# mLSTM and spatial gating block, then two hybrid attention, convolution, recurrence layers

A Trainium2 kernel in Tile, and a series of changes to it. Each change is traced through the code, then its result is given.

`block1` normalises 512 tokens and runs eight mLSTM heads and eight spatially gated heads. `out1` then projects the result. `block2` runs two layers, each combining windowed attention with meta tokens and sinks, a 31-tap convolution, a gated linear recurrence and an output projection. Weights arrive by DMA into `raw`, ScalarE rounds them to a float32r high part and a subtraction makes the low part, and `mm3` accumulates three matmul products in PSUM. Most activations live in the "big" tag of `NSLOT` slots, while PSUM has two "acc" tiles and four "sm" banks. The framework derives the semaphores from tile accesses, and a few `self.after` calls add scheduling edges.

## The inputs

The reference program's inputs, by name, type and shape:

~~~text
x: float32 [1, 512, 2048]
norm_w: float32 [2048]
w_in: float32 [2048, 14352]
conv_w: float32 [4, 2048]
conv_b: float32 [2048]
b_igate: float32 [8]
b_fgate: float32 [8]
mlstm_norm_w: float32 [2048]
sgu_norm_w: float32 [2048]
sgu_norm_b: float32 [2048]
w_spatial: float32 [8, 128, 128]
b_spatial: float32 [8, 128]
w_out: float32 [4096, 2048]
final_norm_w: float32 [2048]
meta_tokens_2: float32 [16, 2048]
ln_in_g_2: float32 [2048]
ln_in_b_2: float32 [2048]
w_in_2: float32 [2, 2048, 5120]
conv_dw_w_2: float32 [2, 31, 512]
conv_dw_b_2: float32 [2, 512]
conv_ln_g_2: float32 [2, 512]
conv_ln_b_2: float32 [2, 512]
conv_pw_w_2: float32 [2, 512, 512]
conv_pw_b_2: float32 [2, 512]
attn_sinks_2: float32 [2, 16]
lru_conv_w_2: float32 [2, 4, 512]
lru_conv_b_2: float32 [2, 512]
lru_wa_2: float32 [2, 8, 64, 64]
lru_ba_2: float32 [2, 512]
lru_wx_2: float32 [2, 8, 64, 64]
lru_bx_2: float32 [2, 512]
lru_lambda_2: float32 [2, 512]
w_out_2: float32 [2, 2048, 2048]
ln_post_g_2: float32 [2, 2048]
ln_post_b_2: float32 [2, 2048]
~~~

## The kernel

This version passes the check below. Parts that the changes do not touch are left out, as marked.

~~~python
import numpy as np
from contextlib import ExitStack
import concourse.bass as bass
import concourse.tile as tile
from concourse import mybir
from concourse._compat import with_exitstack
from concourse.masks import make_identity
F32 = mybir.dt.float32
F32R = mybir.dt.float32r
I32 = mybir.dt.int32
BF16 = mybir.dt.bfloat16
AF = mybir.ActivationFunctionType
ALU = mybir.AluOpType
AX = mybir.AxisListType
PSUM = bass.MemoryType.PSUM
DRAM = bass.MemoryType.DRAM
P = 128
D = 2048
KT = D // P
S = 512
NCH = S // P
NH = 8
NEG = -1e30
META = 16
L2 = S + META
SLOT = L2 + 2
HALF = L2 // 2
PO = 512 - HALF
NSLOT = 62
KB = P + META
VW = 258
ADD, SUB, MUL, MAXOP, MINOP = ALU.add, ALU.subtract, ALU.mult, ALU.max, ALU.min
class Ctx:
    pass
def copy_hi_lo(nc, hi, lo, src):
    a = nc.scalar.copy(hi, src)
    b = nc.vector.tensor_tensor(lo, src, hi.bitcast(F32), op=SUB)
    return a, b
def rsqrt_newton(nc, y, x, tmp, seed):
    nc.vector.tensor_scalar(seed, x.bitcast(I32), -0.5, 1597463007.0, MUL, ADD)
    cur = seed.bitcast(F32)
    for _ in range(3):
        nc.vector.scalar_tensor_tensor(tmp, cur, -0.5, cur, MUL, MUL)
        nc.vector.tensor_tensor(tmp, tmp, x, op=MUL)
        nc.vector.scalar_tensor_tensor(y, tmp, 1.5, cur, ADD, MUL)
        cur = y
def log1p_of_unit(nc, out, e, pool, shape, tag):
    d = pool.tile(shape, F32, tag=tag, name="l1d")
    t = pool.tile(shape, F32, tag=tag, name="l1t")
# ... lines 50 to 58 left out
class Net:
    def __init__(self, ctx, tc, a):
        self.ctx, self.tc, self.nc, self.a = ctx, tc, tc.nc, a
        nc = self.nc
        self.share, self.turn, self.third, self.wmore = False, 0, 0, None
        self.params, self.raw = {}, [None] * KT
        pool = lambda name, bufs, **k: ctx.enter_context(tc.tile_pool(name=name, bufs=bufs, **k))
        self.const = pool("const", 1)
        self.big = pool("big", NSLOT)
        self.wraw = pool("wraw", 3)
        self.whi = pool("whi", 2)
        self.wlo = pool("wlo", 2)
        self.tiny = pool("tiny", 2)
        self.pacc = pool("pacc", 2, space=PSUM)
        self.psm = pool("psm", 4, space=PSUM)
        self.dram = pool("dram", 1, space=DRAM)
        self.ident = self.const.tile([P, P], F32, name="ident")
        make_identity(nc, self.ident)
        self.ones = self.const.tile([P, P], F32, name="ones")
        nc.vector.memset(self.ones, 1.0)
    def slot(self, n=L2, dt=F32, name="slot"):
        return self.big.tile([P, n], dt, tag="big", name=name)
    def acc(self):
        return self.pacc.tile([P, 1024], F32, tag="acc", name="acc")
    def bank(self, name="sm"):
        return self.psm.tile([P, 512], F32, tag="sm", name=name)
    def after(self, ins, other):
        self.tc.add_manual_dep(ins.ins, other.ins.name, mybir.DependencyInfo(mybir.DependencyClass.NoSync, mybir.DependencyReason.DATA),
                               reason="slots in order")
    def weights(self, view, more=None):
        nc = self.nc
        n = view.shape[2]
        shape = [P, view.shape[1], n + (more.shape[2] if more is not None else 0)]
        raw = self.wraw.tile(shape, F32, tag="raw", name="raw")
        nc.sync.dma_start(raw[:, :, :n], view)
        if more is not None:
            nc.gpsimd.dma_start(raw[:, :, n:], more)
        whi, wlo = self.whi, self.wlo
        if self.wmore is not None:
            self.third = (self.third + 1) % 3
            if self.third == 0:
                whi = wlo = self.wmore
        hi = whi.tile(shape, F32R, tag="hi", name="whi")
        lo = wlo.tile(shape, F32R, tag="lo", name="wlo")
        nc.scalar.copy(hi, raw)
        self.turn = (self.turn + 1) % 2
        eng = nc.gpsimd if self.share and self.turn else nc.vector
        eng.tensor_tensor(lo, raw, hi.bitcast(F32), op=SUB)
        return hi, lo
    def mm3(self, outs, wh, wl, xh, xl, first, last):
        mm = self.nc.tensor.matmul
        for o, s in outs:
            mm(o, wh, xh[:, s], start=first, stop=False)
        for o, s in outs:
            mm(o, wh, xl[:, s], start=False, stop=False)
        for o, s in outs:
            mm(o, wl, xh[:, s], start=False, stop=last)
    def stack(self, name, parts, pool=None, rows=None):
        nc = self.nc
        n = sum(int(np.prod(p.shape)) // P for p in parts)
        if rows is None:
            rows = self.const.tile([P, P], F32, tag="stackrows", name=name + "_rows")
        at = 0
        for p in parts:
            k = int(np.prod(p.shape)) // P
            src = p
            if len(p.shape) == 2:
                src = p.rearrange("a b -> (a b)")
            nc.gpsimd.dma_start(rows[at:at + k, :], src.rearrange("(k p) -> k p", p=P))
            at += k
        ps = self.bank()
        nc.tensor.transpose(ps[:, :n], rows[:n, :], self.ident[:n, :n])
        out = (pool or self.const).tile([P, n], F32, name=name)
        nc.vector.tensor_copy(out, ps[:, :n])
        return out
    def bcast_rows(self, cols, n, ps):
        for c in range(n):
            self.nc.tensor.matmul(ps[:, c * P:(c + 1) * P], cols[:, c:c + 1].to_broadcast([P, P]), self.ident,
                                  start=True, stop=True)
        return ps[:, :n * P]
    def block1(self):
        nc, a, tc = self.nc, self.a, self.tc
        with ExitStack() as ctx:
            pool = lambda name, bufs, **k: ctx.enter_context(tc.tile_pool(name=name, bufs=bufs, **k))
            self.w2k = pool("w2k", 5)
            self.w4k = pool("w4k", 4)
            self.sm1 = pool("sm1", 2)
            self.cst1 = pool("cst1", 1)
            self.xT = self.dram.tile([KT, P, S], F32, name="xT")
            self.norm_w = self.stack("nw", [a["norm_w"]], rows=self.slot(P, name="rows"))
            self.cw = self.stack("prmcw", [a["conv_w"]], rows=self.slot(P, name="rows"))
            nc.vector.tensor_scalar(self.cw, self.cw, 0.5, None, MUL)
            self.load_x()
# ... lines 152 to 155 left out
            self.cb = self.const.tile([P, KT], F32, name="cb")
            nc.vector.tensor_scalar(self.cb, cb, 0.5, None, MUL)
            self.mw4 = self.const.tile([P, KT], F32, name="mw4")
# ... lines 159 to 164 left out
    def load_x(self):
        nc, a = self.nc, self.a
        x = a["x"].rearrange("o t d -> (o t) d")
        ss = self.cst1.tile([P, NCH, 4], F32, name="ss")
# ... lines 169 to 176 left out
        for j in range(4):
            xt = [xts[j, c] for c in range(NCH)]
            for c, t in enumerate(xt):
                junk = self.w2k.tile([P, S], F32, tag="w2k", name="junk")
# ... lines 181 to 197 left out
    def norm_x(self):
        nc = self.nc
        ms = self.cst1.tile([P, NCH], F32, name="ms")
        nc.vector.tensor_reduce(ms, self.ss, AX.X, ADD)
        nc.vector.tensor_scalar(ms, ms, 1.0 / D, 1e-6, MUL, ADD)
        r, tmp, seed = (self.cst1.tile([P, NCH], dt, name=n) for n, dt in (("r", F32), ("rt", F32), ("ri", I32)))
# ... lines 204 to 206 left out
        for k in range(KT):
            xs = self.w2k.tile([P, S], F32, tag="w2k", name="xs")
# ... lines 209 to 212 left out
    def proj1(self, col):
        w = self.a["w_in"][:, col:col + 256].rearrange("(k p) c -> p k c", p=P)
        ps = self.acc()
        for kc in range(KT // 4):
            wh, wl = self.ahead.pop(0) if self.ahead else self.weights(w[:, kc * 4:kc * 4 + 4, :])
            for k4 in range(4):
                k = kc * 4 + k4
                for j in range(2):
                    self.mm3([(ps[:, j * S:(j + 1) * S], slice(0, S))], wh[:, k4, j * P:(j + 1) * P],
                             wl[:, k4, j * P:(j + 1) * P], self.Xh[k], self.Xl[k], k == 0, k == KT - 1)
        return ps
# ... lines 224 to 246 left out
    def gates1(self, gs):
# ... lines 248 to 255 left out
        bi = c1.tile([NH, 1], F32, name="bi")
        bf = c1.tile([NH, 1], F32, name="bf")
        nc.gpsimd.dma_start(bi, a["b_igate"].rearrange("(h o) -> h o", o=1))
        nc.gpsimd.dma_start(bf, a["b_fgate"].rearrange("(h o) -> h o", o=1))
        tmp = lambda n: self.w2k.tile([NH, S], F32, tag="w2k", name=n)
# ... lines 261 to 275 left out
        m = c1.tile([NH, NCH + 1], F32, name="m")
        nc.vector.memset(m, 0.0)
        sf = c1.tile([NH, NCH], F32, name="sf")
        for c in range(NCH):
            s = slice(c * P, (c + 1) * P)
            L = slice((c + 1) * P - 1, (c + 1) * P)
# ... lines 282 to 295 left out
        self.ga = c1.tile([P, NCH, NH], F32, name="ga")
        nc.vector.tensor_copy(self.ga, pv[:, :, 0:NH])
        self.gx = c1.tile([P, 3, NCH, NH], F32, name="gx")
        for i in range(3):
            nc.scalar.activation(self.gx[:, i], pv[:, :, 32 * (i + 1):32 * (i + 1) + NH], AF.Exp)
        dg = c1.tile([NH, NH, NCH], F32, name="dg")
# ... lines 302 to 305 left out
        self.sfb = c1.tile([P, NH, NCH], F32, name="sfb")
# ... lines 307 to 309 left out
        self.negI = c1.tile([NH, NH], F32R, name="negI")
        nc.vector.tensor_scalar(self.negI, self.ident[:NH, :NH], -1.0, None, MUL)
        self.cmask = c1.tile([P, P], F32, name="cmask")
# ... lines 313 to 315 left out
    def conv_silu(self, ps, ch, scale, rb=None):
        nc = self.nc
        if rb is not None:
            t = self.w2k.tile([P, S], F32, tag="w2k", name="psr")
# ... lines 320 to 322 left out
        acc = self.w2k.tile([P, S], F32, tag="w2k", name="cacc")
# ... lines 324 to 333 left out
    def mlstm_all(self):
        nc = self.nc
        for pair in range(NH // 2):
# ... lines 337 to 345 left out
            for j in range(2):
                h = pair * 2 + j
                vps = self.proj1_tok(2048 + h * 256, 8192 if h == 0 else None)
                va = [self.w4k.tile([P, NCH, VW], F32R, tag="w4k", name=n) for n in ("vh", "vl")]
# ... lines 350 to 364 left out
                for i in range(2):
                    z = zps[:, i * S:(i + 1) * S]
                    th = self.w2k.tile([P, S], F32, tag="w2k", name="thz")
# ... lines 368 to 372 left out
    def mlstm_head(self, h, q, k, va, y):
        nc = self.nc
        mm = nc.tensor.matmul
        w2k = lambda n: self.w2k.tile([P, S], F32, tag="w2k", name=n)
# ... lines 377 to 386 left out
        E = w2k("E")
# ... lines 388 to 392 left out
        Eh, El = (self.w2k.tile([P, S], F32R, tag="w2k", name=n) for n in ("Eh", "El"))
# ... lines 394 to 397 left out
        kh, kl = (self.sm1.tile([P, NCH - 1, P], F32R, tag=n, name=n, bufs=1) for n in ("kh", "kl"))
# ... lines 399 to 402 left out
        num = self.w4k.tile([P, NCH, 257], F32, tag="w4k", name="num")
        vh, vl = va
        C = None
        for c in range(NCH):
# ... lines 407 to 410 left out
            else:
                ips = self.bank("ips")
                self.mm3([(ips[:, :VW], slice(0, VW))], qh[:, C4[c]], ql[:, C4[c]], *Cs, True, True)
                t2 = self.sm1.tile([P, 257], F32, tag="t2", name="t2")
                nc.scalar.activation(t2, ips[:, :257], AF.Copy, scale=self.gx[:, 0, c, h:h + 1])
                nc.vector.tensor_tensor(num[:, c], nps[:, :257], t2, op=ADD)
            if c < NCH - 1:
                dps = self.bank("dps")
                self.mm3([(dps[:, :VW], slice(0, VW))], kh[:, c], kl[:, c], vh[:, c], vl[:, c], True, True)
                Cn = self.sm1.tile([P, VW], F32, tag="C", name="C")
# ... lines 421 to 424 left out
                C = Cn
                Cs = [self.sm1.tile([P, VW], F32R, tag=n, name=n, bufs=1) for n in ("Ch", "Cl")]
                copy_hi_lo(nc, *Cs, C)
        t4 = lambda n, dt=F32: self.tiny.tile([P, NCH], dt, tag=n, name=n)
# ... lines 429 to 433 left out
        for c in range(NCH):
            junk = self.sm1.tile([P, 256], BF16, tag="junk", name="junk", bufs=1)
# ... lines 436 to 447 left out
    def sgu_all(self):
        nc, a = self.nc, self.a
        mm = nc.tensor.matmul
        for h in range(NH):
            ws = self.sm1.tile([P, P], F32, tag="ws", name="ws", bufs=1)
# ... lines 453 to 457 left out
            wsT = self.sm1.tile([P, P], F32, tag="wsT", name="wsT", bufs=1)
            nc.vector.tensor_scalar(wsT, wps[:, :P], 0.5, None, MUL)
            mm(wps[:, P:2 * P], self.ones, wsT, start=True, stop=True)
            bs = self.sm1.tile([P, P], F32, tag="bs", name="bs", bufs=1)
            nc.gpsimd.dma_start(bs, a["b_spatial"][h:h + 1, :].to_broadcast([P, P]))
            nc.vector.tensor_scalar(bs, bs, 0.5, None, MUL)
            add = self.sm1.tile([P, 2, P], F32, tag="add", name="add", bufs=1)
# ... lines 465 to 468 left out
            vg = self.w4k.tile([P, NCH, 256], F32, tag="w4k", name="vg")
            nc.scalar.activation(vg, vps, AF.Gelu_apprx_tanh)
            bn = self.tiny.tile([P, NCH, 6], F32, tag="bn", name="bn")
            mv = self.tiny.tile([P, NCH, 2], F32, tag="mv", name="mv")
            for c in range(NCH):
                nc.vector.bn_stats(bn[:, c], vg[:, c])
                nc.vector.bn_aggr(mv[:, c], bn[:, c])
            t4 = lambda n, dt=F32: self.tiny.tile([P, NCH], dt, tag=n, name=n)
            var, r = t4("ssq"), t4("r4")
            nc.vector.tensor_scalar(var, mv[:, :, 1], 1e-6, None, ADD)
            rsqrt_newton(nc, r, var, t4("t4"), t4("s4", I32))
            for c in range(NCH):
                nc.vector.tensor_scalar(vg[:, c], vg[:, c], mv[:, c, 0:1], r[:, c:c + 1], SUB, MUL)
            ups = self.proj1(8208 + h * 256)
            y = []
            for i in range(2):
                t = self.slot(S, name="yg")
                nc.scalar.activation(t, ups[:, i * S:(i + 1) * S], AF.Gelu_apprx_tanh)
                y.append(t)
            for i in range(2):
                sps = self.bank("svps")
                for c in range(NCH):
                    mm(sps[:, c * P:(c + 1) * P], vg[:, c, i * P:(i + 1) * P], wsT, start=True, stop=True)
                sv = self.w2k.tile([P, S], F32, tag="w2k", name="sv")
                nc.vector.scalar_tensor_tensor(
                    sv.rearrange("p (c t) -> p c t", c=NCH), sps.rearrange("p (c t) -> p c t", c=NCH),
                    self.sgw[:, 2 * h + i:2 * h + i + 1], add[:, i][:, None, :].to_broadcast([P, NCH, P]), MUL, ADD)
                nc.vector.tensor_tensor(y[i], y[i], sv, op=MUL)
            zps = self.proj1(12304 + h * 256)
            for i in range(2):
                z = zps[:, i * S:(i + 1) * S]
                th = self.w2k.tile([P, S], F32, tag="w2k", name="thz")
# ... lines 501 to 504 left out
    def out1(self):
# ... lines 506 to 509 left out
        CG = 4
        def split(k):
            yh, yl = self.slot(S, F32R, "yh"), self.slot(S, F32R, "yl")
            copy_hi_lo(nc, yh, yl, self.y[k])
            return yh, yl
        ahead = []
        for at in range(0, KT, CG):
            w = a["w_out"][:, at * P:(at + CG) * P].rearrange("(k p) c -> p k c", p=P)
            xrs = []
            for j in range(CG):
                xr = self.slot(S, name="xr")
                nc.sync.dma_start(xr, self.xT[at + j])
                xrs.append(xr)
            if at % (2 * CG):
                ps = [self.bank("ops") for _ in range(CG)]
            else:
                ps = [t[:, j * S:(j + 1) * S] for t in (self.acc(), self.acc()) for j in range(2)]
            final = at + CG == KT
            self.share = False
            for kc in range(KT):
                wh, wl = self.weights(w[:, 2 * kc:2 * kc + 2, :])
                for k2 in range(2):
                    k = 2 * kc + k2
                    yh, yl = ahead.pop(0) if ahead else split(k)
                    for j in range(CG):
                        cs = slice(j * P, (j + 1) * P)
                        self.mm3([(ps[j], slice(0, S))], wh[:, k2, cs], wl[:, k2, cs], yh, yl, k == 0, k == 2 * KT - 1)
                    if final and k % 2 and k // 2 < at:
                        self.raw_split(k // 2, zs[k // 2], self.lng, self.lnb, META)
            self.share = False
            ahead = [] if final else [split(k) for k in range(5)]
# ... lines 541 to 545 left out
            for j in range(CG):
# ... lines 547 to 559 left out
                sq, sq2 = (self.w2k.tile([P, S], F32, tag="w2k", name=n) for n in ("sq", "sq2"))
# ... lines 561 to 569 left out
        t = lambda nm, dt=F32: self.tiny.tile([P, n], dt, tag=nm, name=nm)
# ... lines 571 to 581 left out
        for row, col, meta in ((self.A, A, 1.0), (self.B, B, 0.0)):
            nc.gpsimd.memset(row[:, :META], meta)
            self.token_bcast(row[:, META:], col, self.chunks(0, S))
    def raw_split(self, i, z, g, b, t0):
        nc = self.nc
        h, lo = self.slot(SLOT, F32R, "rh"), self.slot(SLOT, F32R, "rl")
# ... lines 588 to 611 left out
    def taken(self, ps):
        t = self.slot(SLOT, name="xr")
        self.nc.scalar.copy(t, ps)
        return t
    def from_raw(self, t):
# ... lines 617 to 621 left out
        return x
    def chunks(self, t0, t1):
        return [(s, min(s + P, t1)) for s in range(t0, t1, P)]
    def token_sums(self, sums, chunks):
# ... lines 626 to 628 left out
        st = self.tiny.tile([P, m, n], F32, tag="st%d" % (m * n), name="st")
# ... lines 630 to 641 left out
    def variance(self, v, mean, meansq):
        nc = self.nc
        nc.vector.tensor_tensor(v, mean, mean, op=MUL)
        nc.vector.tensor_tensor(v, meansq, v, op=SUB)
        nc.vector.tensor_scalar(v, v, 0.0, None, MAXOP)
# ... lines 647 to 657 left out
    def meta_norm(self):
        nc, a = self.nc, self.a
        t = self.w4k.tile([META, D // 2], F32, tag="w4k", name="mt0")
        t2 = self.w4k.tile([META, D // 2], F32, tag="w4k", name="mt1")
        bn = self.tiny.tile([META, 4, 6], F32, tag="bn", name="mbn")
        mv = self.tiny.tile([META, 2], F32, tag="mv", name="mmv")
# ... lines 664 to 668 left out
        q = lambda nm, dt=F32: self.tiny.tile([META, 1], dt, tag=nm, name=nm)
# ... lines 670 to 678 left out
        self.meta = self.const.tile([P, KT, META], F32, name="meta")
        for k in range(KT):
            nc.vector.tensor_scalar(self.meta[:, k], ps[:, k * META:(k + 1) * META], self.lng[:, k:k + 1], None, MUL)
    def block2(self):
        nc, a, tc = self.nc, self.a, self.tc
        with ExitStack() as ctx:
            pool = lambda name, bufs, **k: ctx.enter_context(tc.tile_pool(name=name, bufs=bufs, **k))
            self.c2 = pool("c2", 1)
            self.w2 = pool("w2", 4)
            self.wmore = pool("wmore", 1)
            self.sp = pool("sp", 4)
            self.kp = pool("kp", 2)
            self.s2 = pool("s2", 2)
            c2 = self.c2
            self.cos = c2.tile([P, L2], F32, name="cos")
            self.sin = c2.tile([P, L2], F32, name="sin")
            nc.gpsimd.dma_start(self.cos, a["c_cos"])
            nc.gpsimd.dma_start(self.sin, a["c_sin"])
            self.band = c2.tile([P, 2, KB], F32, name="band")
# ... lines 698 to 702 left out
            self.mband = c2.tile([META, META], F32, name="mband")
# ... lines 704 to 706 left out
            self.own = c2.tile([P, NH], F32, name="own")
# ... lines 708 to 712 left out
            self.rep = c2.tile([META, NH, META], F32, name="rep")
            nc.vector.tensor_copy(self.rep, self.ident[:META, None, :META].to_broadcast([META, NH, META]))
            for l in range(2):
                self.layer(l, l == 1)
    def proj2(self, l, name, col, rows, xh, xl, t0=0, t1=L2, nc_=1):
        nk = rows // P
        w = self.a[name][l][:, col:col + nc_ * P].rearrange("(k p) c -> p k c", p=P)
# ... lines 720 to 737 left out
        return views[0] if nc_ == 1 else views
    def inproj2(self, l, col, t0=0):
        return self.proj2(l, "w_in_2", col, D, self.Hh, self.Hl, t0)
    def W2(self, name="w2"):
        return self.w2.tile([P, L2], F32, tag="w2", name=name)
    def layer_params(self, l):
        nc, a = self.nc, self.a
        A = lambda n: a[n + "_2"][l]
        pa = self.stack("dw%d" % l, [A("conv_dw_w")])
        nc.vector.tensor_scalar(pa, pa, 0.5, None, MUL)
        pb = self.stack("lp%d" % l, [A(n) for n in ("conv_dw_b", "conv_ln_g", "conv_ln_b", "conv_pw_b", "lru_conv_w",
                                              "lru_conv_b", "lru_ba", "lru_bx", "lru_lambda", "ln_post_g",
                                              "ln_post_b")])
        at = 0
        p = {"dw": pa.rearrange("p (j c) -> p j c", c=4)}
        for n, w in (("dwb", 4), ("clg", 4), ("clb", 4), ("pwb", 4), ("lcw", 16), ("lcb", 4), ("ba", 4), ("bx", 4),
                     ("lam", 4), ("pg", 16), ("pb", 16)):
            p[n] = pb[:, at:at + w]
            at += w
        t = lambda n, w: self.const.tile([P, w], F32, name="%s%d" % (n, l))
        nc.vector.tensor_scalar(pb[:, 4:16], pb[:, 4:16], 0.5, None, MUL)
        p["ban"] = t("ban", 4)
        nc.vector.tensor_scalar(p["ban"], p["ba"], -1.0, None, MUL)
        nc.vector.tensor_scalar(p["bx"], p["bx"], 0.5, None, MUL)
        q = lambda n: self.tiny.tile([P, 4], F32, tag=n, name=n)
        ab, e, lp = q("lab"), q("le"), q("llp")
        nc.scalar.activation(ab, p["lam"], AF.Abs)
        nc.scalar.activation(e, ab, AF.Exp, scale=-1.0)
        log1p_of_unit(nc, lp, e, self.tiny, [P, 4], "l1p")
        nc.vector.tensor_scalar(ab, p["lam"], -1.0, 0.0, MUL, MAXOP)
        nc.vector.tensor_tensor(lp, lp, ab, op=ADD)
        p["clp"], p["cln"] = t("clp", 4), t("cln", 4)
        nc.vector.tensor_scalar(p["clp"], lp, 4.0, None, MUL)
        nc.vector.tensor_scalar(p["cln"], lp, -4.0, None, MUL)
        p["sink"], p["sink8"] = t("sink", 16), t("sinkx", 16)
        nc.gpsimd.dma_start(p["sink"], a["attn_sinks_2"][l:l + 1, :].to_broadcast([P, 16]))
        nc.vector.tensor_scalar(p["sink8"], p["sink"], 8.0, None, MUL)
        self.params[l] = p
    def layer(self, l, last):
# ... lines 777 to 803 left out
        for g in range(2):
            self.keys(self.inproj2(l, 2560 + g * P))
            qs = []
            for i in range(4):
                qs.append(self.rotary(self.inproj2(l, 1536 + (4 * g + i) * P, t0), t0))
                if g == 0:
                    lx[i] = self.lru_tile(l, i, lx[i])
            if g == 0:
                self.lru_end(lx)
            self.attend(g, qs, last, self.conv_norm(cs, parts) if g else iter(()))
            if g == 0:
                cs = [self.conv31(i, self.inproj2(l, 512 + i * P), self.inproj2(l, i * P)) for i in range(4)]
        for i in (0, 1, 2, 3):
            gate(4 + i, 3072 + i * P)
        if not last:
            self.layer_params(1)
        for i in range(4):
            gate(12 + i, 4608 + i * P)
        for i in (4, 5, 6, 7):
            gate(4 + i, 3072 + i * P)
        self.pointwise(l, *parts, last)
        for i in range(4):
            gate(i, 1024 + i * P)
        self.share = False
        (self.out2_last if last else self.out2)(l)
    def gate(self, i, ps, t0):
        nc = self.nc
        th = self.W2("gth")[:, t0:L2]
        nc.scalar.activation(th, ps, AF.Tanh, scale=0.5)
        nc.vector.scalar_tensor_tensor(th, th, 1.0, ps, ADD, MUL)
        nc.gpsimd.tensor_tensor(self.y[i][:, t0:], self.y[i][:, t0:], th, op=MUL)
    def values(self, vs):
# ... lines 836 to 848 left out
        for g in range(2):
# ... lines 850 to 857 left out
            self.vmeta.append(t)
    def rotated(self, ps, t0):
        nc = self.nc
        t, sh = self.W2("rt")[:, t0:L2], self.W2("rs")[:, t0:L2]
        mask = [8 + i if i < 8 else i - 8 if i < 16 else i for i in range(32)]
        nc.vector.stream_shuffle(sh, ps, mask)
        nc.vector.tensor_tensor(t, ps, self.cos[:, t0:], op=MUL)
        nc.gpsimd.tensor_tensor(sh, sh, self.sin[:, t0:], op=MUL)
        return t, sh
    def rotary(self, ps, t0):
        t, sh = self.rotated(ps, t0)
        q = self.slot(name="q")
        self.nc.gpsimd.tensor_tensor(q[:, t0:], t, sh, op=ADD)
        return q
    def keys(self, ps):
        nc = self.nc
        t, sh = self.rotated(ps, 0)
        k, x = (self.kp.tile([P, NCH, KB], F32, tag="k", name=n) for n in ("k", "kx"))
        blocks, meta = (lambda v: v[:, META:].rearrange("p (n k) -> p n k", n=NCH),
                        lambda v: v[:, None, :META].to_broadcast([P, NCH, META]))
        nc.gpsimd.tensor_tensor(k[:, :, :P], blocks(t), blocks(sh), op=ADD)
        nc.gpsimd.tensor_tensor(k[:, :, P:], meta(t), meta(sh), op=ADD)
        for i in range(2):
            nc.scalar.copy(x[64 - 64 * i:128 - 64 * i], k[64 * i:64 * i + 64])
        self.k = [v.rearrange("p n k -> p (n k)") for v in (k, x)]
    def attend(self, g, qs, last, others):
        nc = self.nc
        mm = nc.tensor.matmul
        ys = [self.slot(name="yatt") for _ in range(4)]
        for n in ([] if last else [-1]) + list(range(NCH)):
            nq = META if n < 0 else P
            c0 = 0 if n < 0 else META + n * P
            ps = self.attend_meta(g, qs) if n < 0 else self.attend_block(g, qs, n)
            for p in range(4):
                (nc.vector.tensor_copy if p % 2 else nc.scalar.copy)(ys[p][:, c0:c0 + nq], ps[:, p * P:p * P + nq])
            if n >= 0:
                next(others, None)
        self.y[4 + 4 * g:8 + 4 * g] = ys
    def attend_meta(self, g, qs):
        nc = self.nc
        mm = nc.tensor.matmul
        t8 = lambda nm: self.s2.tile([P, NH], F32, tag=nm, name=nm)[:META]
        pm = self.s2.tile([P, NH, META], F32, tag="pm", name="pm", bufs=1)[:META]
        pss = [self.bank("smp") for _ in range(2)]
        for p in range(4):
            for i in range(2):
                h = slice(64 * i, 64 * i + 64)
                mm(pss[i][:META, p * META:(p + 1) * META], qs[p][h, :META], self.k[p // 2 ^ i][h, P:KB],
                   start=True, stop=True)
        pm2 = pm.rearrange("q (p i) k -> q p i k", i=2)
        for i in range(2):
            nc.vector.tensor_tensor(pm2[:, :, i], pss[i][:META, :4 * META].rearrange("q (p k) -> q p k", p=4),
                                    self.mband[:, None, :].to_broadcast([META, 4, META]), op=ADD)
        mx, nm, es, den = t8("mx"), t8("nm"), t8("es"), t8("den8")
        nc.vector.tensor_reduce(mx, pm, AX.X, MAXOP)
        self.sink(g, mx, nm, es)
        nc.vector.tensor_tensor(pm, pm, mx[:, :, None].to_broadcast([META, NH, META]), op=SUB)
        nc.scalar.activation(pm, pm, AF.Exp, scale=0.125)
        nc.vector.tensor_reduce(den, pm, AX.X, ADD)
        self.inverse(den, es)
        nc.gpsimd.tensor_tensor(pm, pm, den[:, :, None].to_broadcast([META, NH, META]), op=MUL)
        return self.meta_values(g, pm, True)
    def sink(self, g, mx, nm, es):
        nc, n = self.nc, mx.shape[0]
        hs = slice(g * NH, (g + 1) * NH)
        nc.vector.tensor_tensor(mx, mx, self.pc["sink8"][:n, hs], op=MAXOP)
        nc.vector.tensor_scalar(nm, mx, -0.125, None, MUL)
        nc.vector.tensor_tensor(es, nm, self.pc["sink"][:n, hs], op=ADD)
        nc.scalar.activation(es, es, AF.Exp)
    def inverse(self, den, es):
        nc = self.nc
        nc.vector.tensor_tensor(den, den, es, op=ADD)
        nc.vector.reciprocal(den, den)
        nc.vector.tensor_scalar(den, den, 0.5, None, MUL)
    def meta_values(self, g, pm, stop):
        nc = self.nc
        nq = pm.shape[0]
        tp = self.bank("ptm")
        nc.tensor.transpose(tp[:, :nq], pm.rearrange("q h k -> q (h k)"), self.ident[:nq, :nq])
        ptm = self.s2.tile([P, P], F32, tag="ptm", name="ptm")
        nc.vector.tensor_copy(ptm[:, :nq], tp[:, :nq])
        aps = self.bank("att")
        for p in range(4):
            nc.tensor.matmul(aps[:, p * P:p * P + nq], self.vmeta[g][:, p * P:(p + 1) * P], ptm[:, :nq], start=p == 0,
                             stop=stop, skip_group_check=True)
        return aps
    def attend_block(self, g, qs, n):
        nc = self.nc
        mm = nc.tensor.matmul
        qc = slice(META + n * P, META + (n + 1) * P)
        nh = 1 if n == 0 else 2
        w = P * nh + META
        k0 = KB * max(n - 1, 0)
        mask = self.band.rearrange("p a k -> p (a k)")[:, KB:] if n == 0 else self.band.rearrange("p a k -> p (a k)")[:, :w]
        t8 = lambda nm: self.s2.tile([P, NH], F32, tag=nm, name=nm)
        mx, nm, es, den = t8("mx"), t8("nm"), t8("es"), t8("den8")
        ss = []
        for p in range(4):
            pss = [self.bank("sb")[:, :w] for _ in range(2)]
            for i in range(2):
                h = slice(64 * i, 64 * i + 64)
                mm(pss[i], qs[p][h, qc], self.k[p // 2 ^ i][h, k0:k0 + w], start=True, stop=True)
            t = self.sp.tile([P, 2, 2 * P + META], F32, tag="s", name="s")[:, :, :w]
            for i in range(2):
                nc.vector.tensor_tensor_reduce(out=t[:, i], in0=pss[i], in1=mask, scale=1.0, scalar=-3e38, op0=ADD,
                                               op1=MAXOP, accum_out=mx[:, 2 * p + i:2 * p + i + 1])
            ss.append(t)
        self.sink(g, mx, nm, es)
        for h in range(NH):
            t = ss[h // 2][:, h % 2]
            nc.scalar.activation(t, t, AF.Exp, scale=0.125, bias=nm[:, h:h + 1], accum_out=den[:, h:h + 1])
        self.inverse(den, es)
        pm = self.s2.tile([P, NH, META], F32, tag="pm", name="pm", bufs=1)
        for p in range(4):
            d = den[:, 2 * p:2 * p + 2, None]
            nc.gpsimd.tensor_tensor(pm[:, 2 * p:2 * p + 2], ss[p][:, :, P:KB], d.to_broadcast([P, 2, META]), op=MUL)
        aps = self.meta_values(g, pm, False)
        for p in range(4):
            if p % 2:
                for i in range(2):
                    nc.scalar.activation(ss[p][:, i], ss[p][:, i], AF.Copy, scale=den[:, 2 * p + i:2 * p + i + 1])
            else:
                nc.gpsimd.tensor_tensor(ss[p], ss[p], den[:, 2 * p:2 * p + 2, None].to_broadcast([P, 2, w]), op=MUL)
        for s in range(2):
            for i in range(2):
                tp = self.bank("ptb")
                for j in range(nh):
                    for p in range(2):
                        nc.tensor.transpose(tp[:, (2 * j + p) * P:(2 * j + p + 1) * P],
                                            ss[2 * s + p][:, i, j * KB:j * KB + P], self.ident)
                pt = self.sp.tile([P, S], F32, tag="pt", name="pt", bufs=2)
                (nc.vector.tensor_copy if i else nc.scalar.copy)(pt[:, :2 * nh * P], tp[:, :2 * nh * P])
                out = aps[64 * i:64 * i + 64, 2 * s * P:2 * (s + 1) * P]
                for j in range(nh):
                    kv = (n - nh + 1 + j) * P + s * 64
                    mm(out, self.vt[g][:, kv:kv + 64], pt[:, 2 * j * P:2 * (j + 1) * P], start=False,
                       stop=(j == nh - 1), skip_group_check=True)
        return aps
# ... lines 996 to 1004 left out
    def lru_tile(self, l, i, x):
        nc, a, pc = self.nc, self.a, self.pc
        col = lambda n: pc[n][:, i:i + 1]
        out = []
        for n in ("lru_wa_2", "lru_wx_2"):
            bd = self.s2.tile([P, P], F32, tag="bd" + n, name="bd", bufs=1)
            nc.gpsimd.memset(bd, 0.0)
            for b in range(2):
                nc.gpsimd.dma_start(bd[64 * b:64 * b + 64, 64 * b:64 * b + 64], a[n][l, 2 * i + b])
            out.append(self.halves(bd, x))
        r, t, A = self.slot(name="lr"), self.slot(name="lt"), self.slot(name="la")
        for ps, hs in out[0]:
            nc.scalar.activation(r[:, hs], ps, AF.Relu, scale=-1.0, bias=self.pc["ban"][:, i:i + 1])
            nc.scalar.activation(t[:, hs], ps, AF.Abs, bias=col("ba"))
        nc.scalar.activation(r, r, AF.Exp, scale=-1.0)
        nc.scalar.activation(t, t, AF.Tanh, scale=0.5)
        nc.vector.scalar_tensor_tensor(r, t, 1.0, r, ADD, MUL)
        for ps, hs in out[1]:
            nc.scalar.activation(t[:, hs], ps, AF.Tanh, scale=0.5, bias=col("bx"))
        nc.vector.scalar_tensor_tensor(x, t, 1.0, x, ADD, MUL)
        nc.scalar.activation(A, r, AF.Exp, scale=self.pc["cln"][:, i:i + 1])
        nc.scalar.activation(r, r, AF.Tanh, scale=self.pc["clp"][:, i:i + 1])
        nc.scalar.activation(t, A, AF.Square)
        nc.vector.tensor_scalar(t, t, 1.0, None, ADD)
        self.last = nc.vector.scalar_tensor_tensor(r, r, 1e-30, t, MAXOP, MUL)
        return A, r, x
    def lru_end(self, tiles):
        nc = self.nc
        for A, w, x in tiles:
            s = nc.scalar.activation(w, w, AF.Sqrt)
            self.after(s, self.last)
        for i, (A, w, x) in enumerate(tiles):
            nc.vector.scalar_tensor_tensor(x, x, 0.25, w, MUL, MUL)
            nc.vector.tensor_tensor_scan(w, A, x, 0.0, MUL, ADD)
            self.y[12 + i] = w
    def conv31(self, i, gps, vps):
        nc = self.nc
        th = self.slot(name="cth")
        nc.scalar.activation(th, gps, AF.Tanh, scale=0.5)
        nc.vector.scalar_tensor_tensor(th, th, 1.0, vps, ADD, MUL)
        c = self.slot(name="conv")
        nc.vector.tensor_scalar(c, th, self.pc["dw"][:, 30, i:i + 1], self.pc["dwb"][:, i:i + 1], MUL, ADD)
        for j in range(29, -1, -1):
            s = 30 - j
            nc.vector.scalar_tensor_tensor(c[:, s:], th[:, :L2 - s], self.pc["dw"][:, j, i:i + 1], c[:, s:], MUL, ADD)
        return c
    def halves(self, w, t):
# ... lines 1052 to 1056 left out
        return out
    def conv_norm(self, cs, parts):
        nc, pc = self.nc, self.pc
        s, q = self.slot(name="csum"), self.slot(name="csq")
        nc.gpsimd.tensor_tensor(s, cs[0], cs[1], op=ADD)
        nc.gpsimd.tensor_tensor(s, s, cs[2], op=ADD)
        nc.gpsimd.tensor_tensor(s, s, cs[3], op=ADD)
        m = self.halves(self.ones, s)
        yield
        for i, c in enumerate(cs):
            for ps, hs in m:
                nc.vector.scalar_tensor_tensor(c[:, hs], ps, -1.0 / 512, c[:, hs], MUL, ADD)
            if i == 0:
                nc.scalar.activation(q, c, AF.Square)
            else:
                t = self.slot(name="csq")
                nc.scalar.activation(t, c, AF.Square)
                nc.gpsimd.tensor_tensor(q, q, t, op=ADD)
        for ps, hs in self.halves(self.ones, q):
            nc.vector.tensor_scalar(s[:, hs], ps, 1.0 / 512, 1e-5, MUL, ADD)
        yield
        r, tmp = self.slot(name="crs"), self.slot(name="ctm")
        rsqrt_newton(nc, r, s, tmp, q.bitcast(I32))
        hs, ls = [], []
        for i, c in enumerate(cs):
            nc.gpsimd.tensor_tensor(c, c, r, op=MUL)
            nc.vector.tensor_scalar(c, c, pc["clg"][:, i:i + 1], pc["clb"][:, i:i + 1], MUL, ADD)
            th = self.slot(name="ct")
            nc.scalar.activation(th, c, AF.Tanh)
            nc.vector.scalar_tensor_tensor(c, th, 1.0, c, ADD, MUL)
            h, lo = self.slot(L2, F32R, "ch"), self.slot(L2, F32R, "cl")
            copy_hi_lo(nc, h, lo, c)
            hs.append(h)
            ls.append(lo)
        parts += [hs, ls]
    def pointwise(self, l, hs, ls, last):
        nc, a, pc = self.nc, self.a, self.pc
        t0 = META if last else 0
        for ct in range(2):
            wh, wl = self.weights(a["conv_pw_w_2"][l][:, ct * 256:(ct + 1) * 256].rearrange("(k p) c -> p k c", p=P))
            for j in range(2):
# ... lines 1098 to 1106 left out
                self.y[i] = self.slot(name="yc")
                nc.scalar.activation(self.y[i][:, t0:], view, AF.Identity, scale=0.5, bias=pc["pwb"][:, i:i + 1])
    def split_y(self, ts):
        nc = self.nc
        yh, yl, prev = [], [], None
        for k in range(KT):
            h = self.slot(L2, F32R, "y2h")
            lo = (self.slot(L2, F32R, "y2l") if k < KT - 3 else
                  (self.kp if k < KT - 1 else self.sp).tile([P, L2], F32R, tag="k" if k < KT - 1 else "s", name="y2l"))
            first, then = copy_hi_lo(nc, h[:, ts], lo[:, ts], self.y[k][:, ts])
            if prev is not None:
                self.after(first, prev)
            prev = then
            yh.append(h)
            yl.append(lo)
        self.y = None
        return yh, yl
    def out2(self, l):
        nc, pc = self.nc, self.pc
        alpha = 4.0 ** 0.25
        yh, yl = self.split_y(slice(0, L2))
        s1, s2, cab = (self.sp.tile([P, L2], F32, tag="s", name=n) for n in ("sum1", "sum2", "cab"))
        for i in range(KT):
            ps = self.proj2(l, "w_out_2", i * P, D, yh, yl)
# ... lines 1131 to 1134 left out
            if i == 0:
                for ps, hs in self.halves(self.ones, z):
                    nc.vector.tensor_scalar(cab[:, hs], ps, 1.0 / P, None, MUL)
            nc.vector.tensor_tensor(z, z, cab, op=SUB)
# ... lines 1139 to 1149 left out
        q = lambda nm, dt=F32: self.tiny.tile([P, len(ch)], dt, tag=nm + "5", name=nm)
# ... lines 1151 to 1158 left out
    def out2_last(self, l):
# ... lines 1160 to 1182 left out
        for j in range(4):
            for t, n in ((g, "ln_post_g_2"), (b, "ln_post_b_2")):
                row = self.slot(S, name="row")
                nc.gpsimd.dma_start(row, a[n][l:l + 1, j * S:(j + 1) * S].to_broadcast([P, S]))
                t.append(row)
        bn = self.s2.tile([P, NCH, 4, 6], F32, tag="fbn", name="fbn", bufs=1)
        for j, cs in ((0, (0, 1, 2, 3)), (3, (0, 1)), (1, (0, 1, 2, 3)), (2, (0, 1, 2, 3)), (3, (2, 3))):
            if j < 2 or cs[0] == 2:
                accs = [self.acc() for _ in range(len(cs) // 2)]
                outs = [t[:, i * S:(i + 1) * S] for t in accs for i in range(2)]
            else:
                outs = [self.bank("ops") for _ in cs]
            w = a["w_out_2"][l][:, j * S:(j + 1) * S].rearrange("(k p) c -> p k c", p=P)
            for kc in range(0, KT, 2):
                wh, wl = self.weights(w[:, kc:kc + 2, :])
                for k2 in range(2):
                    k = kc + k2
                    for c, o in zip(cs, outs):
                        ts = slice(META + c * P, META + (c + 1) * P)
                        mm(o, yh[k][:, ts], wh[:, k2], start=(k == 0), stop=False)
                        mm(o, yh[k][:, ts], wl[:, k2], start=False, stop=False)
                        mm(o, yl[k][:, ts], wh[:, k2], start=False, stop=(k == KT - 1))
            for c, o in zip(cs, outs):
                nc.vector.tensor_tensor(z[c][j], z[c][j], o, op=ADD)
                nc.vector.bn_stats(bn[:, c, j], z[c][j])
            if j == 2:
                self.out_tokens((0, 1), z, bn, g, b)
        self.out_tokens((2, 3), z, bn, g, b)
    def out_tokens(self, cs, z, bn, g, b):
        nc, out = self.nc, self.a["out"]
        n = len(cs)
        t = lambda nm, dt=F32: self.tiny.tile([P, n], dt, tag=nm + "f", name=nm)
        mv = self.tiny.tile([P, n, 2], F32, tag="mvf", name="mvf")
        for i, c in enumerate(cs):
            nc.vector.bn_aggr(mv[:, i], bn[:, c].rearrange("p a b -> p (a b)"))
        v, r, m = t("ov"), t("or"), t("om")
        nc.vector.tensor_scalar(v, mv[:, :, 1], 1e-5, None, ADD)
        rsqrt_newton(nc, r, v, t("t4"), t("s4", I32))
        prev = nc.vector.scalar_tensor_tensor(m, mv[:, :, 0], -1.0, r, MUL, MUL)
        late = cs[0] > 0
        for i, j in ((0, 0), (0, 3), (1, 0), (1, 3), (0, 2), (0, 1), (1, 2), (1, 1)):
            x = z[cs[i]][j]
            if j % 2:
                nc.scalar.activation(x, x, AF.Identity, scale=r[:, i:i + 1], bias=m[:, i:i + 1])
                (nc.gpsimd if j == 3 else nc.vector).tensor_tensor(x, x, g[j], op=MUL)
                (nc.vector if late and (i, j) == (0, 1) else nc.gpsimd).tensor_tensor(x, x, b[j], op=ADD)
            else:
                t = nc.vector.scalar_tensor_tensor(x, x, mv[:, i, 0:1], g[j], SUB, MUL)
                if late:
                    self.after(t, prev)
                prev = nc.vector.scalar_tensor_tensor(x, x, r[:, i:i + 1], b[j], MUL, ADD)
            nc.sync.dma_start(out[0, cs[i] * P:(cs[i] + 1) * P, j * S:(j + 1) * S], x)
@with_exitstack
def tile_net(ctx, tc, args, stage=99):
    net = Net(ctx, tc, args)
    net.block1()
    net.block2()
# ... lines 1240 to 1248 left out
_INS = ["x", "norm_w", "w_in", "conv_w", "conv_b", "b_igate", "b_fgate", "mlstm_norm_w", "sgu_norm_w", "sgu_norm_b",
# ... lines 1250 to 1253 left out
def kernel(**inputs):
# ... lines 1255 to 1260 left out
    for n, v in values.items():
        arrays[f"in_{n}_dram"] = v
        args[n] = nc.dram_tensor(f"in_{n}_dram", v.shape, mybir.dt.from_np(v.dtype), kind="ExternalInput").ap()
    args["out"] = nc.dram_tensor("out_0_dram", (1, S, D), F32, kind="ExternalOutput").ap()
# ... lines 1265 to 1269 left out
~~~

## The check

Each version is built for the chip and then run in the instruction-level simulator with its race detector on. The run must end, and the outputs must be finite and agree with the reference within bounds. A version can fail by a data race (a PSUM bank conflict among them), a semaphore race, a deadlock, NaN or inf, wrong values, a read of memory that it has not written, or a refusal by the build. The simulator fills memory that was never written with NaN and refuses most reads of bytes that still belong to an earlier tile. Tile gives a tile its slot at its first write; tiles of one tag take their slots in the order in which the code first writes them, while other ready work may be reordered; a deadlock over slots is found when the kernel is built.

## Change 1, to the kernel above

This one passes the check and is taken as given; a later change starts from it.

~~~diff
--- before.py
+++ after.py
@@ -26,7 +26,7 @@
 SLOT = L2 + 2
 HALF = L2 // 2
 PO = 512 - HALF
-NSLOT = 62
+NSLOT = 60
 KB = P + META
 VW = 258
 ADD, SUB, MUL, MAXOP, MINOP = ALU.add, ALU.subtract, ALU.mult, ALU.max, ALU.min
@@ -144,6 +144,7 @@
             self.w4k = pool("w4k", 4)
             self.sm1 = pool("sm1", 2)
             self.cst1 = pool("cst1", 1)
+            self.more1 = pool("more1", 2)
             self.xT = self.dram.tile([KT, P, S], F32, name="xT")
             self.norm_w = self.stack("nw", [a["norm_w"]], rows=self.slot(P, name="rows"))
             self.cw = self.stack("prmcw", [a["conv_w"]], rows=self.slot(P, name="rows"))
@@ -482,7 +483,7 @@
             ups = self.proj1(8208 + h * 256)
             y = []
             for i in range(2):
-                t = self.slot(S, name="yg")
+                t = self.more1.tile([P, S], F32, tag="yg", name="yg") if h == NH - 1 else self.slot(S, name="yg")
                 nc.scalar.activation(t, ups[:, i * S:(i + 1) * S], AF.Gelu_apprx_tanh)
                 y.append(t)
             for i in range(2):
@@ -687,7 +688,7 @@
             self.w2 = pool("w2", 4)
             self.wmore = pool("wmore", 1)
             self.sp = pool("sp", 4)
-            self.kp = pool("kp", 2)
+            self.kp = pool("kp", 4)
             self.s2 = pool("s2", 2)
             c2 = self.c2
             self.cos = c2.tile([P, L2], F32, name="cos")
@@ -810,11 +811,13 @@
                     lx[i] = self.lru_tile(l, i, lx[i])
             if g == 0:
                 self.lru_end(lx)
-            self.attend(g, qs, last, self.conv_norm(cs, parts) if g else iter(()))
+            self.attend(g, qs, last)
             if g == 0:
                 cs = [self.conv31(i, self.inproj2(l, 512 + i * P), self.inproj2(l, i * P)) for i in range(4)]
+        norm = self.conv_norm(cs, parts)
         for i in (0, 1, 2, 3):
             gate(4 + i, 3072 + i * P)
+            next(norm, None)
         if not last:
             self.layer_params(1)
         for i in range(4):
@@ -865,22 +868,35 @@
         nc.gpsimd.tensor_tensor(sh, sh, self.sin[:, t0:], op=MUL)
         return t, sh
     def rotary(self, ps, t0):
+        nc = self.nc
         t, sh = self.rotated(ps, t0)
-        q = self.slot(name="q")
-        self.nc.gpsimd.tensor_tensor(q[:, t0:], t, sh, op=ADD)
-        return q
+        nc.gpsimd.tensor_tensor(t, t, sh, op=ADD)
+        qs = [self.slot(L2, F32R, "q") for _ in range(2)]
+        lower, upper = slice(0, 64), slice(64, P)
+        for q, a, b in zip(qs, (lower, upper), (upper, lower)):
+            nc.scalar.copy(q[a, t0:], t[a])
+            nc.vector.tensor_tensor(q[b, t0:], t[a], q[a, t0:].bitcast(F32), op=SUB)
+        return qs
     def keys(self, ps):
         nc = self.nc
         t, sh = self.rotated(ps, 0)
-        k, x = (self.kp.tile([P, NCH, KB], F32, tag="k", name=n) for n in ("k", "kx"))
+        nc.gpsimd.tensor_tensor(t, t, sh, op=ADD)
         blocks, meta = (lambda v: v[:, META:].rearrange("p (n k) -> p n k", n=NCH),
-                        lambda v: v[:, None, :META].to_broadcast([P, NCH, META]))
-        nc.gpsimd.tensor_tensor(k[:, :, :P], blocks(t), blocks(sh), op=ADD)
-        nc.gpsimd.tensor_tensor(k[:, :, P:], meta(t), meta(sh), op=ADD)
-        for i in range(2):
-            nc.scalar.copy(x[64 - 64 * i:128 - 64 * i], k[64 * i:64 * i + 64])
-        self.k = [v.rearrange("p n k -> p (n k)") for v in (k, x)]
-    def attend(self, g, qs, last, others):
+                        lambda v: v[:, None, :META].to_broadcast([v.shape[0], NCH, META]))
+        self.k = []
+        for s in range(2):
+            src = t[64 * s:64 * s + 64]
+            hi, lo = (self.kp.tile([P, NCH, KB], F32R, tag="k", name=n) for n in ("kh", "kl"))
+            for i in range(2):
+                h, l = hi[64 * i:64 * i + 64], lo[64 * i:64 * i + 64]
+                for cs, view in ((slice(0, P), blocks), (slice(P, KB), meta)):
+                    nc.scalar.copy(h[:, :, cs], view(src))
+                    nc.vector.tensor_tensor(l[:, :, cs], view(src), h[:, :, cs].bitcast(F32), op=SUB)
+            self.k.append([v.rearrange("p n k -> p (n k)") for v in (hi, lo)])
+    def scores(self, ps, qs, p, i, qc, kc):
+        for j, k in enumerate(self.k[p // 2]):
+            self.nc.tensor.matmul(ps, qs[p][i][:, qc], k[:, kc], start=j == 0, stop=j == 1)
+    def attend(self, g, qs, last):
         nc = self.nc
         mm = nc.tensor.matmul
         ys = [self.slot(name="yatt") for _ in range(4)]
@@ -890,8 +906,6 @@
             ps = self.attend_meta(g, qs) if n < 0 else self.attend_block(g, qs, n)
             for p in range(4):
                 (nc.vector.tensor_copy if p % 2 else nc.scalar.copy)(ys[p][:, c0:c0 + nq], ps[:, p * P:p * P + nq])
-            if n >= 0:
-                next(others, None)
         self.y[4 + 4 * g:8 + 4 * g] = ys
     def attend_meta(self, g, qs):
         nc = self.nc
@@ -901,9 +915,7 @@
         pss = [self.bank("smp") for _ in range(2)]
         for p in range(4):
             for i in range(2):
-                h = slice(64 * i, 64 * i + 64)
-                mm(pss[i][:META, p * META:(p + 1) * META], qs[p][h, :META], self.k[p // 2 ^ i][h, P:KB],
-                   start=True, stop=True)
+                self.scores(pss[i][:META, p * META:(p + 1) * META], qs, p, i, slice(0, META), slice(P, KB))
         pm2 = pm.rearrange("q (p i) k -> q p i k", i=2)
         for i in range(2):
             nc.vector.tensor_tensor(pm2[:, :, i], pss[i][:META, :4 * META].rearrange("q (p k) -> q p k", p=4),
@@ -955,8 +967,7 @@
         for p in range(4):
             pss = [self.bank("sb")[:, :w] for _ in range(2)]
             for i in range(2):
-                h = slice(64 * i, 64 * i + 64)
-                mm(pss[i], qs[p][h, qc], self.k[p // 2 ^ i][h, k0:k0 + w], start=True, stop=True)
+                self.scores(pss[i], qs, p, i, qc, slice(k0, k0 + w))
             t = self.sp.tile([P, 2, 2 * P + META], F32, tag="s", name="s")[:, :, :w]
             for i in range(2):
                 nc.vector.tensor_tensor_reduce(out=t[:, i], in0=pss[i], in1=mask, scale=1.0, scalar=-3e38, op0=ADD,
@@ -1111,7 +1122,7 @@
         yh, yl, prev = [], [], None
         for k in range(KT):
             h = self.slot(L2, F32R, "y2h")
-            lo = (self.slot(L2, F32R, "y2l") if k < KT - 3 else
+            lo = (self.slot(L2, F32R, "y2l") if k < KT - 5 else
                   (self.kp if k < KT - 1 else self.sp).tile([P, L2], F32R, tag="k" if k < KT - 1 else "s", name="y2l"))
             first, then = copy_hi_lo(nc, h[:, ts], lo[:, ts], self.y[k][:, ts])
             if prev is not None:
~~~

## Change 2, to the kernel above

~~~diff
--- before.py
+++ after.py
@@ -915,7 +915,7 @@
         nc.scalar.activation(pm, pm, AF.Exp, scale=0.125)
         nc.vector.tensor_reduce(den, pm, AX.X, ADD)
         self.inverse(den, es)
-        nc.gpsimd.tensor_tensor(pm, pm, den[:, :, None].to_broadcast([META, NH, META]), op=MUL)
+        nc.vector.tensor_tensor(pm, pm, den[:, :, None].to_broadcast([META, NH, META]), op=MUL)
         return self.meta_values(g, pm, True)
     def sink(self, g, mx, nm, es):
         nc, n = self.nc, mx.shape[0]
@@ -953,13 +953,16 @@
         mx, nm, es, den = t8("mx"), t8("nm"), t8("es"), t8("den8")
         ss = []
         for p in range(4):
-            pss = [self.bank("sb")[:, :w] for _ in range(2)]
-            for i in range(2):
+            pss = [self.bank("sb") for _ in range(2)]
+            prev = nc.scalar.copy(pss[0][:, w:w + 1], self.ones[:, 0:1])
+            for i in (1, 0):
                 h = slice(64 * i, 64 * i + 64)
-                mm(pss[i], qs[p][h, qc], self.k[p // 2 ^ i][h, k0:k0 + w], start=True, stop=True)
+                m = mm(pss[i][:, :w], qs[p][h, qc], self.k[p // 2 ^ i][h, k0:k0 + w], start=True, stop=True)
+                self.after(m, prev)
+                prev = m
             t = self.sp.tile([P, 2, 2 * P + META], F32, tag="s", name="s")[:, :, :w]
             for i in range(2):
-                nc.vector.tensor_tensor_reduce(out=t[:, i], in0=pss[i], in1=mask, scale=1.0, scalar=-3e38, op0=ADD,
+                nc.vector.tensor_tensor_reduce(out=t[:, i], in0=pss[i][:, :w], in1=mask, scale=1.0, scalar=-3e38, op0=ADD,
                                                op1=MAXOP, accum_out=mx[:, 2 * p + i:2 * p + i + 1])
             ss.append(t)
         self.sink(g, mx, nm, es)
@@ -970,15 +973,13 @@
         pm = self.s2.tile([P, NH, META], F32, tag="pm", name="pm", bufs=1)
         for p in range(4):
             d = den[:, 2 * p:2 * p + 2, None]
-            nc.gpsimd.tensor_tensor(pm[:, 2 * p:2 * p + 2], ss[p][:, :, P:KB], d.to_broadcast([P, 2, META]), op=MUL)
+            nc.vector.tensor_tensor(pm[:, 2 * p:2 * p + 2], ss[p][:, :, P:KB], d.to_broadcast([P, 2, META]), op=MUL)
         aps = self.meta_values(g, pm, False)
         for p in range(4):
-            if p % 2:
-                for i in range(2):
-                    nc.scalar.activation(ss[p][:, i], ss[p][:, i], AF.Copy, scale=den[:, 2 * p + i:2 * p + i + 1])
-            else:
-                nc.gpsimd.tensor_tensor(ss[p], ss[p], den[:, 2 * p:2 * p + 2, None].to_broadcast([P, 2, w]), op=MUL)
+            for i in range(2):
+                nc.scalar.activation(ss[p][:, i], ss[p][:, i], AF.Copy, scale=den[:, 2 * p + i:2 * p + i + 1])
         for s in range(2):
+            pts = []
             for i in range(2):
                 tp = self.bank("ptb")
                 for j in range(nh):
~~~

In attention, GpSimd multiplies move to VectorE and ScalarE, a scalar copy into column `w` of `pss[0]` precedes the score matmuls, now issued in reverse order with manual dependencies, and an unused list appears. Two things are to be checked: whether `pss[0]` and `pss[1]` are first written in the order their "sm" slots require, and whether the copied column leaves the scores read by `tensor_tensor_reduce` intact.

`pss` takes two banks of tag "sm". The first write to `pss[0]` is `nc.scalar.copy(pss[0][:, w:w + 1], self.ones[:, 0:1])`; the first to `pss[1]` is the matmul at i = 1. The `self.after` edges run copy, matmul 1, matmul 0, which is the code order. Matmul 0 now also waits for the slot of `pss[1]`, but none of the readers that free that slot waits for matmul 0 of this p. The four slots cover two values of p, and the earlier pairs are freed by `tensor_tensor_reduce` calls that precede in code; the older banks that p = 0 and 1 take over are freed by readers that do not wait for these scores. The order of first writes closes no circle.

`w` is 144 for n = 0 and 272 otherwise, inside the 512 columns of a bank. The matmul writes `[:, :w]` and the reduce reads `[:, :w]`, so column `w` is outside both. The copy and matmul 0 share a bank and are serialised by its dependency tracking. The Trainium skill's page "PSUM — Partial Sum Buffer" states that ScalarE writes leave the written-bits alone, and `start=True` overwrites the addressed columns, so the scores stay intact.

Verdict: it passes the check.

Result: the version passed the check.

## Change 3, on top of change 1

~~~diff
--- before.py
+++ after.py
@@ -688,7 +688,7 @@
             self.w2 = pool("w2", 4)
             self.wmore = pool("wmore", 1)
             self.sp = pool("sp", 4)
-            self.kp = pool("kp", 4)
+            self.kp = pool("kp", 2)
             self.s2 = pool("s2", 2)
             c2 = self.c2
             self.cos = c2.tile([P, L2], F32, name="cos")
~~~

The pool `kp`, which holds the split key tiles and some `y2l` tiles, is given two buffers instead of four. Two things are to be checked: whether every `kh` and `kl` tile that `keys` writes under tag "k" can get a slot while `scores` still needs the earlier ones, and whether the four `y2l` tiles that `split_y` takes from `kp` can get slots before their readers finish.

`keys` takes `kh` and `kl` under tag "k" in each pass of `for s in range(2)`: four tiles for two slots. Pass s = 0 fills both, so `kh` of s = 1 needs one back. `scores` reads `self.k[p // 2]`, so the first pair is read at p = 0 and 1 of every block, last at n = 3.

In layer 0 `attend` begins with n = -1. The two "smp" banks of `attend_meta` need p = 2 and 3, hence the second pair, before `pm` is complete. The "ptm" bank in `meta_values` is first written by a transpose of `pm`. Every "sb" bank of n = 0 to 3 follows "ptm" in tag "sm". The circle is: second `kh`, slot of the first pair, scores at n = 3, their "sb" banks, "ptm", `pm`, scores at p = 2, second `kh`.

`split_y` holds a second fault: k = 11 to 14 put four `y2l` tiles in `kp`, while every output tile of `out2` needs all 16. That code follows `attend` in the layer, so the key tiles block first.

Verdict: it deadlocks.

Result: the version deadlocked.

~~~text
DeadlockException: Deadlock detected!
Tile lp1_rows_18839 (needed by I-18840, InstDMACopy from kernel.py::127) is waiting for a slot of tag 'stackrows' of pool 'const' (bufs=1); all of that tag's slots are held by dw1_rows_18832.
Tile kh_15022 (needed by I-15024, InstTensorCopy from kernel.py::893) is waiting for a slot of tag 'k' of pool 'kp' (bufs=2); all of that tag's slots are held by kh_15012, kl_15013.
Tile bd_23673 (needed by I-23674, InstMemset from kernel.py::1022) is waiting for a slot of tag 'bdlru_wa_2' of pool 's2' (bufs=1); all of that tag's slots are held by bd_23566.
Tile bd_23681 (needed by I-23682, InstMemset from kernel.py::1022) is waiting for a slot of tag 'bdlru_wx_2' of pool 's2' (bufs=1); all of that tag's slots are held by bd_23574.
[cut]
~~~

## Change 4, to the kernel above

~~~diff
--- before.py
+++ after.py
@@ -1124,6 +1124,7 @@
     def out2(self, l):
         nc, pc = self.nc, self.pc
         alpha = 4.0 ** 0.25
+        self.zs = None
         yh, yl = self.split_y(slice(0, L2))
         s1, s2, cab = (self.sp.tile([P, L2], F32, tag="s", name=n) for n in ("sum1", "sum2", "cab"))
         for i in range(KT):
@@ -1185,9 +1186,20 @@
                 row = self.slot(S, name="row")
                 nc.gpsimd.dma_start(row, a[n][l:l + 1, j * S:(j + 1) * S].to_broadcast([P, S]))
                 t.append(row)
+        gb = []
+        for j in range(3):
+            src, hi, lo = self.slot(S, name="gbs")[:2], self.slot(S, F32R, "gbh")[:2], self.slot(S, F32R, "gbl")[:2]
+            for i, n in enumerate(("ln_post_g_2", "ln_post_b_2")):
+                nc.gpsimd.dma_start(src[i:i + 1], a[n][l:l + 1, j * S:(j + 1) * S])
+            copy_hi_lo(nc, hi, lo, src)
+            t = self.slot(S, F32R, "gb")[:5]
+            for r, part in enumerate((hi[0:1], hi[0:1], lo[0:1], hi[1:2], lo[1:2])):
+                nc.gpsimd.dma_start(t[r:r + 1], part)
+            gb.append(t)
         bn = self.s2.tile([P, NCH, 4, 6], F32, tag="fbn", name="fbn", bufs=1)
-        for j, cs in ((0, (0, 1, 2, 3)), (3, (0, 1)), (1, (0, 1, 2, 3)), (2, (0, 1, 2, 3)), (3, (2, 3))):
-            if j < 2 or cs[0] == 2:
+        first, later, both = (0, 1), (2, 3), (0, 1, 2, 3)
+        for at, (j, cs) in enumerate(((0, both), (1, both), (2, first), (3, first), (2, later), (3, later))):
+            if at != 1:
                 accs = [self.acc() for _ in range(len(cs) // 2)]
                 outs = [t[:, i * S:(i + 1) * S] for t in accs for i in range(2)]
             else:
@@ -1205,33 +1217,58 @@
             for c, o in zip(cs, outs):
                 nc.vector.tensor_tensor(z[c][j], z[c][j], o, op=ADD)
                 nc.vector.bn_stats(bn[:, c, j], z[c][j])
-            if j == 2:
-                self.out_tokens((0, 1), z, bn, g, b)
-        self.out_tokens((2, 3), z, bn, g, b)
-    def out_tokens(self, cs, z, bn, g, b):
+                if c in later and j < 3:
+                    nc.vector.tensor_tensor(z[c][j], z[c][j], g[j], op=MUL)
+            if cs == first and j == 3:
+                self.out_tokens(first, z, bn, g, b, None)
+        self.out_tokens(later, z, bn, g, b, gb)
+    def out_tokens(self, cs, z, bn, g, b, gb):
         nc, out = self.nc, self.a["out"]
         n = len(cs)
         t = lambda nm, dt=F32: self.tiny.tile([P, n], dt, tag=nm + "f", name=nm)
         mv = self.tiny.tile([P, n, 2], F32, tag="mvf", name="mvf")
         for i, c in enumerate(cs):
             nc.vector.bn_aggr(mv[:, i], bn[:, c].rearrange("p a b -> p (a b)"))
-        v, r, m = t("ov"), t("or"), t("om")
+        v, r = t("ov"), t("or")
         nc.vector.tensor_scalar(v, mv[:, :, 1], 1e-5, None, ADD)
         rsqrt_newton(nc, r, v, t("t4"), t("s4", I32))
-        prev = nc.vector.scalar_tensor_tensor(m, mv[:, :, 0], -1.0, r, MUL, MUL)
-        late = cs[0] > 0
-        for i, j in ((0, 0), (0, 3), (1, 0), (1, 3), (0, 2), (0, 1), (1, 2), (1, 1)):
+        def away(i, j):
+            nc.sync.dma_start(out[0, cs[i] * P:(cs[i] + 1) * P, j * S:(j + 1) * S], z[cs[i]][j])
+        def plain(i, j):
             x = z[cs[i]][j]
-            if j % 2:
-                nc.scalar.activation(x, x, AF.Identity, scale=r[:, i:i + 1], bias=m[:, i:i + 1])
-                (nc.gpsimd if j == 3 else nc.vector).tensor_tensor(x, x, g[j], op=MUL)
-                (nc.vector if late and (i, j) == (0, 1) else nc.gpsimd).tensor_tensor(x, x, b[j], op=ADD)
-            else:
-                t = nc.vector.scalar_tensor_tensor(x, x, mv[:, i, 0:1], g[j], SUB, MUL)
-                if late:
-                    self.after(t, prev)
-                prev = nc.vector.scalar_tensor_tensor(x, x, r[:, i:i + 1], b[j], MUL, ADD)
-            nc.sync.dma_start(out[0, cs[i] * P:(cs[i] + 1) * P, j * S:(j + 1) * S], x)
+            nc.vector.scalar_tensor_tensor(x, x, mv[:, i, 0:1], g[j], SUB, MUL)
+            last = nc.vector.scalar_tensor_tensor(x, x, r[:, i:i + 1], b[j], MUL, ADD)
+            away(i, j)
+            return last
+        if gb is None:
+            for i in range(n):
+                for j in range(4):
+                    plain(i, j)
+            return
+        m = self.tiny.tile([P, n], F32, tag="omf", name="om")
+        m5 = self.tiny.tile([P, n, 5], F32R, tag="om5", name="om5")
+        nc.vector.memset(m5[:, :, 3:].bitcast(F32), 1.0)
+        nc.vector.scalar_tensor_tensor(m, mv[:, :, 0], -1.0, r, MUL, MUL)
+        nc.vector.tensor_copy(m5[:, :, 0], m)
+        nc.vector.tensor_copy(m5[:, :, 2], m5[:, :, 0])
+        nc.vector.tensor_tensor(m5[:, :, 1], m, m5[:, :, 0].bitcast(F32), op=SUB)
+        ps = self.bank("mrps")
+        for i in range(n):
+            nc.tensor.transpose(ps[:5, i * P:(i + 1) * P], m5[:, i].bitcast(F32), self.ident)
+        rows = self.slot(S, F32R, "mrows")[:5]
+        nc.scalar.copy(rows[:, :n * P], ps[:5, :n * P])
+        prev = None
+        for i in range(n):
+            prev = plain(i, 3)
+        for i in range(n):
+            for j in range(3):
+                x = z[cs[i]][j]
+                ps = self.bank("gbps")
+                nc.tensor.matmul(ps, rows[:, i * P:(i + 1) * P], gb[j], start=True, stop=True)
+                u = nc.vector.scalar_tensor_tensor(x, x, r[:, i:i + 1], ps, MUL, ADD)
+                self.after(u, prev)
+                prev = u
+                away(i, j)
 @with_exitstack
 def tile_net(ctx, tc, args, stage=99):
     net = Net(ctx, tc, args)
~~~

The final layer reorders its output blocks and, for later tokens, pre-multiplies `z` by `g` and adds the mean and bias terms through a five-row matmul; `out2` also clears `self.zs`. Two things are to be checked: whether the `m5` columns and `gb` rows pair to give the normalised result with `bn_stats` taken from unscaled `z`, and whether the added "big" tiles fit beside `yh`, `yl`, `z`, `g` and `b`.

`m` is -mean times `r`. The `m5` columns are the rounded `m`, the remainder `m` minus column 0, the rounded `m` again, 1 and 1. The `gb` rows are high g, high g, low g, high b and low b. Their five products sum to m·g + b without the product of the two low parts. `bn_stats` reads `z[c][j]` before the `MUL` by `g[j]` rewrites it, and that write is ordered behind the read. So `x` times `r` plus `ps` is (z - mean)·r·g + b. Block j = 3 is never pre-multiplied and goes through `plain`.

`split_y` puts 16 `yh` and 13 `yl` in "big", since `k < KT - 3`. With eight "row" tiles and the 16 `z` tiles, counted in "big" although their first writes are left out, that is 53. Each pass over j takes `gbs`, `gbh`, `gbl` and `gb`; the first three have their last reader inside the pass. The peak is two old `gb` plus four, 59. Afterwards three `gb` and one `mrows` make 57. Both stay under `NSLOT = 62`, so every first write gets a slot.

Verdict: it passes the check.

Result: the version passed the check.
